# A change to a kernel

A Trainium2 kernel in raw Bass. Each change is traced through the code before it is run; then its result is given, and at the end why.

## The inputs

From the reference program:

~~~python
D_MODEL = 2048
BATCH = 1
SEQ = 128
DEPTH = 2
DEC_BATCH = 1
DEC_SEQ = 128
PAST_LEN = 128
GRID_W = 64
D_MIX = D_MODEL
HEAD_DIM = 128
N_HEADS = (D_MIX // 2) // HEAD_DIM
N_KV_HEADS = 2
GROUP = N_HEADS // N_KV_HEADS
D_ATTN = N_HEADS * HEAD_DIM
D_KV = N_KV_HEADS * HEAD_DIM
ROPE_THETA = 10000.0
Q_BLOCK = 128
D_CONV = D_MIX // 4
CONV_WIDTH = 3
D_RWKV = D_MIX // 4
RWKV_HEAD = 64
RWKV_HEADS = D_RWKV // RWKV_HEAD
DECAY_RANK = 32
A_RANK = 32
GATE_RANK = 96
D_RWKV_IN = 3 * D_RWKV + DECAY_RANK + A_RANK + GATE_RANK
D_IN = D_ATTN + 2 * D_KV + 3 * D_CONV + D_RWKV_IN
SPLIT_IN = [D_ATTN, D_ATTN + D_KV, D_ATTN + 2 * D_KV, D_ATTN + 2 * D_KV + D_CONV,
            D_ATTN + 2 * D_KV + 2 * D_CONV, D_ATTN + 2 * D_KV + 3 * D_CONV]
SPLIT_RWKV = [D_RWKV, 2 * D_RWKV, 3 * D_RWKV, 3 * D_RWKV + DECAY_RANK,
              3 * D_RWKV + DECAY_RANK + A_RANK]
D_FF = -(-(8 * D_MODEL) // (3 * 256)) * 256
N_MOD = 6
EPS = 1e-6
GN_EPS = 64e-5
def setup_inputs(seed: int = 0) -> dict:
    key = jax.random.key(seed)
    ks = jax.random.split(key, 32)
    def nrm(i, shape, scale):
        return jax.random.normal(ks[i], shape, jnp.float32) * scale
    L, D = DEPTH, D_MODEL
    return {
        'x_prompt': nrm(0, (BATCH, SEQ, D), 1.0),
        'x_sample': nrm(1, (DEC_BATCH, DEC_SEQ, D), 1.0),
        'cache_k': nrm(2, (DEC_BATCH, L, PAST_LEN, N_KV_HEADS, HEAD_DIM), 1.0),
        'cache_v': nrm(3, (DEC_BATCH, L, PAST_LEN, N_KV_HEADS, HEAD_DIM), 1.0),
        'state_rwkv': nrm(4, (DEC_BATCH, L, 2, RWKV_HEADS, RWKV_HEAD, RWKV_HEAD), 0.1),
        'c': nrm(5, (DEC_BATCH, D), 1.0),
        'c_ctx': nrm(6, (D,), 1.0),
        'w_ada': nrm(7, (L, D, N_MOD * D), D ** -0.5),
        'b_ada': nrm(8, (L, N_MOD * D), 0.01),
        'norm_g': 1.0 + nrm(9, (L, 4, D), 0.05),
        'w_in': nrm(10, (L, D, D_IN), D ** -0.5),
        'q_norm': 1.0 + nrm(11, (L, HEAD_DIM), 0.05),
        'k_norm': 1.0 + nrm(12, (L, HEAD_DIM), 0.05),
        'conv_w': nrm(13, (L, CONV_WIDTH, D_CONV), CONV_WIDTH ** -0.5),
        'rwkv_mu': 0.5 + nrm(14, (L, D_RWKV_IN), 0.1),
        'rwkv_w0': nrm(15, (L, 2, D_RWKV), 1.0),
        'rwkv_w_up': nrm(16, (L, 2, DECAY_RANK, D_RWKV), 0.1),
        'rwkv_a0': nrm(17, (L, 2, D_RWKV), 0.1),
        'rwkv_a_up': nrm(18, (L, 2, A_RANK, D_RWKV), 0.1),
        'rwkv_g_up': nrm(19, (L, GATE_RANK, D_RWKV), GATE_RANK ** -0.5),
        'rwkv_k_k': 0.85 + nrm(20, (L, D_RWKV), 0.02),
        'rwkv_k_a': 1.0 + nrm(21, (L, D_RWKV), 0.02),
        'rwkv_r_k': nrm(22, (L, RWKV_HEADS, RWKV_HEAD), 0.1),
        'rwkv_ln_g': 1.0 + nrm(23, (L, D_RWKV), 0.05),
        'rwkv_ln_b': nrm(24, (L, D_RWKV), 0.01),
        'w_out': nrm(25, (L, D_MIX, D), D_MIX ** -0.5),
        'w_gate': nrm(26, (L, D, D_FF), D ** -0.5),
        'w_up': nrm(27, (L, D, D_FF), D ** -0.5),
        'w_down': nrm(28, (L, D_FF, D), D_FF ** -0.5),
    }
def setup_inputs(seed=0):
    import zlib
    import numpy as np
    out = dict(_drawn_inputs(seed))
    spreads = {}
    factors = {'state_rwkv': 8.0, 'q_norm': 8.0, 'rwkv_ln_g': 6.694, 'rwkv_ln_b': 54.455}
    for name, (base, spread) in spreads.items():
        noise = np.random.default_rng([zlib.crc32(name.encode()), seed]).standard_normal(out[name].shape)
        drawn = base * np.exp(spread * noise) if base else spread * noise
        out[name] = __import__('jax').numpy.asarray(drawn.astype(out[name].dtype))
    for name, factor in factors.items():
        out[name] = (out[name] * factor).astype(out[name].dtype)
    return out
~~~

## The kernel

This version passes the check below. Parts that the changes do not touch are left out, as marked.

~~~python
from contextlib import ExitStack
import numpy as np
import concourse.bass as bass
from concourse import mybir
F32 = mybir.dt.float32
F32R = mybir.dt.float32r
U32 = mybir.dt.uint32
ALU = mybir.AluOpType
ACT = mybir.ActivationFunctionType
AX = mybir.AxisListType.X
P = 128
LAYERS = 2
D = 2048
KT = D // P
NW = 512
# ... lines 16 to 46 left out
Q_LAYER = Q_FFN + FF_TILES * 6
ADA_EARLY = 8
FFN_CHUNKS = 3 * CPT
C_ID, C_BO, C_BM, C_LV = 0, 128, 256, 384
# ... lines 51 to 58 left out
COL_MU, COL_W0, COL_A0, COL_KK, COL_KA, COL_RK, COL_LG, COL_LB, COL_CV = 0, 14, 22, 30, 34, 38, 42, 46, 50
# ... lines 60 to 62 left out
COLS = COL_B + 6 * KT
VSTEPS, FSTEPS = 68, 27
# ... lines 65 to 97 left out
def hybrid_trunk(nc, A, O):
    ctx = ExitStack()
    with ctx:
# ... lines 101 to 105 left out
        actH = sb("actH", [P, KT, 256], F32R)
        actL = sb("actL", [P, KT, 256], F32R)
# ... lines 108 to 112 left out
        col = sb("col", [P, COLS])
# ... lines 114 to 124 left out
        mixF = sb("mixF", [P, 12, 256])
# ... lines 126 to 128 left out
        bank = [ctx.enter_context(nc.psum_tensor(f"bank{i}", [P, NW], F32)) for i in range(8)]
        ident = con[:, C_ID:C_ID + P]
        blk1 = con[:, C_BO:C_BO + P]
# ... lines 132 to 147 left out
        with ExitStack() as ph:
            uT = sb("uT", [P, 14, 2, 130], F32, ph)
            with ExitStack() as ph2:
# ... lines 151 to 153 left out
                ksq = sb("ksq", [P, 2, P], F32, ph2)
                nrm = sb("nrm", [P, 2, P], F32, ph2)
# ... lines 156 to 162 left out
                E1 = sb("E1", [P, 2, 2, 129], F32, ph2)
                E2 = sb("E2", [P, 2, 2, 129], F32, ph2)
                amid = sb("amid", [P, 8], F32, ph2)
                kd = sb("kd", [P, 2, 2, P], F32, ph2)
                KR = sb("KR", [P, 2, 2, 2, P], F32, ph2)
                be = sb("be", [P, 2, 2, P], F32, ph2)
                ga = sb("ga", [P, 2, 2, P], F32, ph2)
# ... lines 170 to 173 left out
                rows3 = sb("rows3", [P, 2, NW], F32, ph2)
# ... lines 175 to 195 left out
        bg0 = kd
        CT = tmp3[:].rearrange("p n g t -> p (n g t)")[:, 0:8 * HALF].rearrange("p (d s t) -> p d s t", d=2, s=4)
        U = ga[:].rearrange("p d g t -> p (d g t)").rearrange("p (d s t) -> p d s t", d=2, s=4)
        Rs = sa_[:, 2:4].rearrange("p d g t -> p (d g) t")
        SA = be[:].rearrange("p d g t -> p (d g) t")
# ... lines 201 to 217 left out
        rr_v, rp_T = sem("rr_v"), sem("rp_T")
# ... lines 219 to 225 left out
        u_T, u_a, u_v, mix_hi = sem("u_T"), sem("u_a"), sem("u_v"), sem("mix_hi")
# ... lines 227 to 231 left out
        rw_bo, rw_bon, rw_bg, rw_bgT, rw_bgs = sem("rw_bo"), sem("rw_bon"), sem("rw_bg"), sem("rw_bgT"), sem("rw_bgs")
        rw_mA = sem("rw_mA")
        rw_bv, rw_lo = sem("rw_bv"), sem("rw_lo")
        rw_R, rw_Rs, rw_SA, rw_SAs = sem("rw_R"), sem("rw_Rs"), sem("rw_SA"), sem("rw_SAs")
        lv_X0, lv_C, lv_U, lv_Us, lv_XM, lv_X = (sem(n) for n in ("lv_X0", "lv_C", "lv_U", "lv_Us", "lv_XM", "lv_X"))
# ... lines 237 to 261 left out
        class Steps:
# ... lines 263 to 266 left out
            def mark(self, ins):
                ins.then_inc(self.s, 1)
                self.n += 1
            def sync(self):
                self.eng.wait_ge(self.s, self.base + self.n)
            def step(self, ins):
                self.mark(ins)
                self.sync()
            def end(self):
# ... lines 276 to 278 left out
        def col1(c):
            return col[:, c:c + 1]
        def dyn(ap, start, size):
            return ap[:, bass.ds(start, size)]
        block = ctx.enter_context(nc.Block())
        @block.sync
        def _(sp):
# ... lines 286 to 293 left out
            def load_tile(q, w, n0, width=NW):
                for c in range(CPT):
                    load(q, c, w[:, 2 * c:2 * c + 2, bass.ds(n0, width)], width)
            def load_down(q, w, j):
                for c in range(2 * OUT_TILES):
                    n0 = (c // 2) * NW
                    load(q, c, w[:, bass.ds(j * 4 + 2 * (c % 2), 2), n0:n0 + NW])
# ... lines 301 to 337 left out
        def _(act):
# ... lines 339 to 344 left out
            def tile_done(q):
                act.wait_ge(chunk_used, q * 4 + (CPT + SLOTS))
            def evac(q, out, b, width=NW):
                tile_done(q)
# ... lines 349 to 352 left out
            def norm(it, tf, sh):
                act.wait_ge(nt_m, it + 1)
                for b in range(8):
# ... lines 356 to 368 left out
                    act.activation(actH[:, 4 * kq:4 * kq + 4, g * P:(g + 1) * P],
                                   tf[:, b % 2].rearrange("p (k t) -> p k t", k=4), ACT.Copy).then_inc(nt_hi, 1)
            def parameters(l, part):
# ... lines 372 to 375 left out
                if part == 0:
# ... lines 377 to 382 left out
                if part == 1:
                    for c, name in ((COL_KK, "rwkv_k_k"), (COL_KA, "rwkv_k_a"), (COL_LG, "rwkv_ln_g"), (COL_LB, "rwkv_ln_b")):
                        put(prm[c:c + 4, 0, :], row(A[name][l]))
                if part == 2:
                    put(prm[COL_RK:COL_RK + 4, 0, :], A["rwkv_r_k"][l].rearrange("(r a) b -> r (a b)", a=2))
# ... lines 388 to 390 left out
                if part == 3:
# ... lines 392 to 396 left out
                if part == 4:
# ... lines 398 to 444 left out
            def heads_out(l, g):
                act.wait_ge(at_O, (l * 2 + g) * 2 + 1)
                act.activation(mixF[:, 0:4, g * P:(g + 1) * P], bank[6][:].rearrange("p (h t) -> p h t", h=4),
# ... lines 448 to 461 left out
            def rwkv(l):
# ... lines 463 to 465 left out
                for f in range(FT):
                    it = kept(act, l * FT + f)
                    qa = kept(act, l * Q_LAYER + Q_ADA2 + f * 8)
                    act.activation(wS[:], wla[:, :, bass.ds(f * P, P)], ACT.Copy)
                    act.activation(gS[:], wg[:, bass.ds(f * P, P)], ACT.Copy).then_inc(rw_stage, 1)
                    act.wait_ge(rw_lo, it + 1)
                    act.wait_ge(rw_lr, it + 1)
                    for d in range(2):
                        e = act.activation(sig[d], bank[1][:, d * 256:(d + 1) * 256], ACT.Sigmoid,
                                           bias=dyn(col, f + (COL_W0 + 4 * d), 1))
                    e.then_inc(rw_sig, 1)
                    for d in range(2):
                        e = act.activation(aa[d], bank[2][:, d * 256:(d + 1) * 256], ACT.Sigmoid,
                                           bias=dyn(col, f + (COL_A0 + 4 * d), 1))
                    e.then_inc(rw_aa, 1)
                    act.wait_ge(rw_ns, it + 1)
                    act.activation(ksq[:], nrm[:], ACT.Sqrt).then_inc(rw_rs, 1)
                    act.wait_ge(rw_VS, it + 1)
                    act.activation(Vt[:], bank[3][:, 0:256].rearrange("p (g c) -> p g c", g=2), ACT.Copy).then_inc(rw_Vt, 1)
                    act.wait_ge(rw_c, it + 1)
                    for d in range(2):
                        for g in range(2):
                            n = 2 * d + g
                            act.activation(E1[:, d, g], cs[:, d, g], ACT.Exp, bias=amid[:, n:n + 1], scale=-ALPHA)
                            e = act.activation(E2[:, d, g], cs[:, d, g], ACT.Exp, bias=amid[:, 4 + n:5 + n], scale=ALPHA)
                    e.then_inc(rw_E, 1)
                    part = bass.ds(f * 3, 3)
                    act.activation(actH[:, part], mixF[:, part], ACT.Copy).then_inc(mix_hi, 1)
                    act.wait_ge(rw_R, it + 1)
                    act.activation(Rs, bank[6][:].rearrange("p (n i) -> p n i", n=4), ACT.Copy).then_inc(rw_Rs, 1)
                    def levels(n, q, first=False):
                        for w in range(2):
# ... lines 498 to 506 stand in the diff
                    levels(it * (2 * LEVELS), qa + 2, first=True)
                    for v in range(1, LEVELS // 2):
                        levels(kept(act, it * (2 * LEVELS) + v * 4), kept(act, qa + 2 + v * 2))
                    for half, (done, said) in enumerate(((rw_S1, rw_S1s), (rw_SA, rw_SAs))):
                        act.wait_ge(done, it + 1)
                        for d in range(2):
                            hs = halves[d][half]
                            e = act.activation(SA[hs, 2 * d:2 * d + 2], bank[7][hs, 2 * d * P:(2 * d + 2) * P].rearrange(
                                "p (n i) -> p n i", n=2), ACT.Copy, scale=-1.0)
                        e.then_inc(said, 1)
                    act.wait_ge(rw_ST, it + 1)
                    act.activation(STs[:], bank[1][:, 0:2 * RH].rearrange("p (d j) -> p d j", d=2), ACT.Copy).then_inc(ST_v, 1)
                    act.wait_ge(ST_v, it + 1)
                    for d in range(2):
                        act.dma_start(O["new_rwkv"][0][l][d].rearrange("(f h) i j -> f (h i) j", h=2)[f],
                                      STs[:, d]).then_inc(st_out, 16)
                    if f == FT - 1:
                        hi(l * Q_LAYER + Q_WOUT, 0, 2)
                    act.wait_ge(rw_yc, it + 1)
                    act.activation(yy[1], yy[0], ACT.Square).then_inc(rw_y2, 1)
                    act.wait_ge(rw_vs, it + 1)
                    act.activation(yy[3], yy[2], ACT.Sqrt).then_inc(rw_vr, 1)
                    act.wait_ge(rw_o, it + 1)
                    act.activation(actH[:, bass.ds(f + 12, 1), :], yy[0].unsqueeze(1), ACT.Copy).then_inc(rw_hi, 1)
                    act.wait_ge(st_out, it * 32 + 32)
                    settle(act)
            def ffn(l):
                ql = l * Q_LAYER
                def gate(q, j):
                    tile_done(q)
# ... lines 537 to 584 left out
            for l in range(LAYERS):
                ql = kept(act, l * Q_LAYER)
                squares(xs, x)
                if l == 0:
                    for part in range(5):
                        parameters(l, part)
# ... lines 591 to 643 left out
        def _(pool):
# ... lines 645 to 652 left out
            for l in range(LAYERS):
                pool.wait_ge(sq_in, l * 8 + 2)
                settle(pool)
                pool.tensor_scalar(ms, ss, 1.0 / D, EPS, ALU.mult, ALU.add).then_inc(ms_in, 1)
# ... lines 657 to 677 left out
                for f in range(FT):
                    it = kept(pool, l * FT + f)
                    for h in range(2):
                        hs = slice(RH * h, RH * h + RH)
                        e = pool.tensor_copy(s0bd[hs, :, hs], s0all[hs, :, bass.ds(f, 1), :].rearrange("p d f j -> p (d f) j"))
# ... lines 683 to 702 left out
                    for d in range(2):
                        e = pool.tensor_tensor(X[:, d, :, HALF:P], CT[:, d], unit, ALU.add)
# ... lines 705 to 707 left out
                    for v in range(1, LEVELS):
                        n = kept(pool, it * (2 * LEVELS) + v * 2)
                        for d in range(2):
                            pool.wait_ge(lv_U, n + (d + 1))
                            settle(pool)
                            pool.tensor_tensor(CT[:, d], AC[:, d],
                                               con[:, bass.ds(v * HALF + C_LV, HALF)].unsqueeze(1).broadcast_to([P, 4, HALF]),
# ... lines 715 to 726 left out
        def _(pe):
            def mm(out, a, b, start=True, stop=True):
                return pe.matmul(out, a, b, start=start, stop=stop, skip_group_check=True)
            def gemm(s, banks, width=NW, normed=None, mixed=None):
                for c in range(CPT):
# ... lines 732 to 736 left out
                    for n in range(2):
                        k = 2 * c + n
                        for g in range(2):
                            out = bank[banks[g]][:, 0:width]
                            Hk, Lk = actH[:, k, g * P:(g + 1) * P], actL[:, k, g * P:(g + 1) * P]
                            mm(out, Hk, hiW[:, c % LEAD, n, 0:width], k == 0, False)
                            mm(out, Hk, loW[:, c % SLOTS, n, 0:width], False, False)
                            e = mm(out, Lk, hiW[:, c % LEAD, n, 0:width], False, k == KT - 1)
# ... lines 745 to 748 left out
            def ada_chunks(q, c0, c1, b, k0=None):
                for c in range(c0, c1):
                    pe.wait_ge(raw_full[c % SLOTS], q * 8 + 16 * (c // SLOTS + 1))
                    for n in range(2):
                        k = 2 * c + n if k0 is None else k0 + 2 * (c - c0) + n
                        strip = 32 * (k % 4)
                        e = mm(bank[b][strip:strip + 32, :], csR[:, 2 * k:2 * k + 32], rawW[:, c % SLOTS, n], k < 4, k >= KT - 4)
                    e.then_inc(chunk_used, 1)
            def turn_rows(rows, b):
                for j in range(4):
                    e = mm(bank[b][:, 2 * j:2 * j + 2], rows[:, j * P:(j + 1) * P], con[:, C_SELT:C_SELT + 2])
# ... lines 760 to 767 left out
            def residual(it, part):
                pe.wait_ge(rg_m, it + 1)
                for g in range(2):
                    for n in range(4):
                        for j in range(4):
                            e = mm(bank[4 * g + n][:, j * P:(j + 1) * P],
                                   modT[:, part, 4 * n + j, g:g + 1].broadcast_to([P, P]), ident)
# ... lines 775 to 785 left out
            def win(l, i0, i1):
                sl = l * S_LAYER
                for i in range(i0, i1):
# ... lines 789 to 795 left out
                    for n in range(2):
                        k = 2 * c + n
                        for g in range(2):
                            out = bank[2 * (t % 2) + g][:, 0:width]
                            Hk, Lk = actH[:, k, g * P:(g + 1) * P], actL[:, k, g * P:(g + 1) * P]
                            mm(out, Hk, hiW[:, i % LEAD, n, 0:width], k == 0, False)
                            mm(out, Hk, loW[:, i % SLOTS, n, 0:width], False, False)
                            e = mm(out, Lk, hiW[:, i % LEAD, n, 0:width], False, k == KT - 1)
# ... lines 804 to 824 left out
            def scores(l, g):
# ... lines 826 to 832 left out
                for h in range(NH):
                    e = mm(bank[4 + h // per][:, (h % per) * nk:(h % per) * nk + nk], qT[:, h], kT[:, h // 4, 0:nk])
# ... lines 835 to 844 left out
            def heads_out(l, g):
                it = l * 2 + g
                evacuated(l, 2)
                for v in range(NKV):
                    pe.wait_ge((at_pa, at_pv)[v], it + 1)
                    for k in range(g + 1):
                        V = proj[:, g, D_QK + v * HD:D_QK + (v + 1) * HD] if k == 0 else ctxv[:, v]
                        e = mm(bank[6 + v][:], V, pT[:, k, 4 * v:4 * v + 4].rearrange("p h t -> p (h t)"), k == 0, k == g)
# ... lines 853 to 890 left out
            def rwkv(l):
                pe.wait_ge(u_v, l * 3 + 3)
                settle(pe)
                for f in range(FT):
                    it = kept(pe, l * FT + f)
                    qa = kept(pe, l * Q_LAYER + Q_ADA2 + f * 8)
                    flat = lambda t: t.rearrange("p g t -> p (g t)")
                    ada_chunks(qa, 0, 8, 7)
# ... lines 899 to 901 left out
                    for d in range(2):
                        mm(bank[1][:, d * 256:(d + 1) * 256], wS[0:32, d], flat(xwa[0:32]))
                        mm(bank[2][:, d * 256:(d + 1) * 256], wS[32:64, d], flat(xwa[32:64]))
                    mm(bank[6][:, 0:256], gS[:], flat(xg[:])).then_inc(rw_lr, 1)
                    pe.wait_ge(rw_sq, it + 1)
                    mm(bank[0][:, 0:256], blk1, flat(ksq[:])).then_inc(rw_nrm, 1)
                    pe.wait_ge(rw_v, it + 1)
                    pe.wait_ge(rw_s0, it + 2)
                    for g in range(2):
                        pe.transpose(bank[3][:, g * P:(g + 1) * P], rkv[:, 2, g], ident)
                    for d in range(2):
                        e = pe.transpose(bank[3][:, 256 + d * P:256 + (d + 1) * P], s0bd[:, d], ident)
                    e.then_inc(rw_VS, 1)
                    pe.wait_ge(rr_v, it * 4 + 1)
                    ada_chunks(qa + 2, 0, 6, 7)
                    pe.wait_ge(rw_sig, it + 1)
                    for d in range(2):
                        pe.wait_ge(rw_kr, it * 2 + (d + 1))
                        if d == 1:
                            pe.wait_ge(rw_Vt, it + 1)
                            pe.wait_ge(rw_S0s, it + 1)
                        for m, left in enumerate((be, ga)):
                            if d == 1 and m == 1:
                                pe.wait_ge(rw_mA, it * 2 + 1)
                                settle(pe)
                            for g in range(2):
                                for h in range(2):
                                    hs = slice(RH * h, RH * h + RH)
                                    e = mm(bank[AB_BANK[d][m][h]][:, g * 256:(g + 1) * 256], left[hs, d, g],
                                           KR[hs, d, g].rearrange("p a t -> p (a t)"))
                        e.then_inc(rw_A, 1)
                    ada_chunks(qa + 2, 6, 8, 7)
                    pe.wait_ge(rw_m, it * 2 + 2)
                    for d in range(2):
                        for g in range(2):
                            n = 2 * d + g
                            if g == 1:
                                mm(bank[6][:, n * P:(n + 1) * P], KR[:, d, g, 0], S0s[:, d], True, False)
                            for h in range(2):
# ... lines 941 to 949 stand in the diff
                            for d in range(2):
                                pe.wait_ge(lv_C, n + (2 * w + d + 1))
                                pe.wait_ge(lv_X, n + (2 * w + d + 1))
                                settle(pe)
                                for s in range(4):
                                    for hs in halves[0]:
                                        e = mm(bank[d][hs, s * HALF:(s + 1) * HALF], CT[hs, d, s], X[hs, d, s, 0:HALF])
                                e.then_inc(lv_U, 1)
                            if w == 1 and first:
                                pe.wait_ge(lv_X0, it + 1)
                            for d in range(2):
                                if w == 0 and first:
                                    continue
                                pe.wait_ge(lv_Us, m + (2 * w + d - 1))
                                settle(pe)
                                for s in range(4):
                                    for hs in halves[0]:
                                        out = bank[2 + d][hs, s * P:(s + 1) * P]
                                        mm(out[:, 0:HALF], X[hs, d, s, HALF:P], U[hs, d, s])
                                        e = mm(out[:, HALF:P], U[hs, d, s], X[hs, d, s, HALF:P])
                                e.then_inc(lv_XM, 1)
# ... lines 971 to 983 stand in the diff
                        levels(it * (2 * LEVELS) + v * 4, it * (2 * LEVELS - 2) + v * 4, v, first=v == 0)
                    pe.wait_ge(rw_bgs, it + 1)
                    pe.wait_ge(lv_X, it * (2 * LEVELS) + (2 * LEVELS + 2))
                    for half, (ready, done) in enumerate(((rw_Rs, rw_S1), (rw_R2, rw_SA))):
                        pe.wait_ge(ready, it + 1)
                        settle(pe)
                        for g in range(2):
                            for h in range(2):
                                for d in range(2):
                                    n, hs = 2 * d + g, halves[d][half]
                                    e = mm(bank[7][hs, n * P + h * RH:n * P + (h + 1) * RH], X[hs, d, 2 * g + h, HALF:P],
                                           Rs[hs, n, h * RH:(h + 1) * RH])
                        e.then_inc(done, 1)
                        ada_chunks(qa + 6, 4 * half, 4 * half + 2, 3)
                        if half == 0:
# ... lines 999 to 1004 stand in the diff
                                    for d in range(2):
                                        n, (one, two) = 2 * d + g, halves[d]
                                        e = mm(bank[6][two, n * P + h * RH:n * P + (h + 1) * RH],
                                               AE[one, d, 2 * g + h, two], SA[one, n, h * RH:(h + 1) * RH])
                            e.then_inc(rw_W2, 1)
                            ada_chunks(qa + 6, 2, 4, 3)
                    pe.wait_ge(rw_SAs, it + 1)
                    for g in range(2):
                        if g == 1:
                            mm(bank[0][:, P:256], S0s[:, 0], KR[:, 0, 1, 1], True, False)
                            mm(bank[0][:, P:256], S0s[:, 1], KR[:, 1, 1, 1], False, False)
                        for h in range(2):
                            hs = slice(RH * h, RH * h + RH)
                            for d in range(2):
                                mm(bank[0][hs, g * P:(g + 1) * P], SA[:, 2 * d + g, hs], AE[:, d, 2 * g + h, P:256],
                                   g == 0 and d == 0, False)
                                e = mm(bank[0][hs, g * P:(g + 1) * P], Vt[:, g, hs], BF[:, d, 2 * g + h, P:256], False, d == 1)
                    e.then_inc(rw_Y, 1)
                    for d in range(2):
                        for h in range(2):
                            hs = slice(RH * h, RH * h + RH)
                            mm(bank[1][hs, d * RH:(d + 1) * RH], SA[:, 2 * d, hs], bgt[:, d, 0, hs], True, False)
                            e = mm(bank[1][hs, d * RH:(d + 1) * RH], Vt[:, 0, hs], bgt[:, d, 1, hs], False, True)
                    e.then_inc(rw_ST, 1)
                    ada_chunks(qa + 6, 6, 8, 3)
                    pe.wait_ge(rw_y, it + 1)
                    mm(bank[2][:, 0:256], blkm, yy[0]).then_inc(rw_mean, 1)
                    pe.wait_ge(rw_y2, it + 1)
                    mm(bank[2][:, 256:512], blkm, yy[1]).then_inc(rw_var, 1)
                    pe.wait_ge(rr_v, it * 4 + 4)
                    turn_rows(rows3[:, 1], 5).then_inc(rp_T, 1)
            def ffn(l):
# ... lines 1037 to 1043 left out
                def products(out, H, L, i, slot, first, last):
                    mm(out, H, hiW[:, i[0] % LEAD, i[1]], first, False)
                    mm(out, H, loW[:, slot, i[1]], False, False)
                    return mm(out, L, hiW[:, i[0] % LEAD, i[1]], False, last)
# ... lines 1048 to 1063 left out
                def block_with_ada(j):
                    for i in range(FFN_CHUNKS):
# ... lines 1066 to 1081 left out
                        for m in range(2):
                            for g in range(2):
                                if i < 2 * CPT:
                                    k, H, L, b, last = 2 * (i % CPT) + m, actH, actL, 2 * (i // CPT), KT - 1
# ... lines 1086 to 1177 left out
        def _(dve):
            S = Steps(dve, vsteps, VSTEPS)
            R = Steps(dve, fsteps, FSTEPS)
            TT, TS, STT = dve.tensor_tensor, dve.tensor_scalar, dve.scalar_tensor_tensor
            def lo(s, c0, c1, width=NW):
                for c in range(c0, c1):
                    dve.wait_ge(hi_ready, s * 4 + (c + 1))
                    slot = c % SLOTS
                    TT(loW[:, slot, :, 0:width], rawW[:, slot, :, 0:width], hiW[:, c % LEAD, :, 0:width].bitcast(F32),
                       ALU.subtract).then_inc(lo_ready, 1)
            def tile_done(q):
                dve.wait_ge(chunk_used, q * 4 + (CPT + SLOTS))
            def evac(q, out, b, width=NW):
                tile_done(q)
                dve.tensor_copy(out, bank[b][:, 0:width]).then_inc(evac_v, 1)
            mod = modT[:].rearrange("p m k g -> p (m k g)")
            def ada(q, i, a):
                for t in range(2):
                    qt = q + 2 * t
                    tile_done(qt)
                    dve.tensor_copy(rows1[:, t], bank[2 * t][:]).then_inc(rows_out, 1)
                for t in range(2):
                    dve.wait_ge(ada_post, a + (t + 1))
                    dve.tensor_copy(mod[:, bass.ds(i * 16 + 8 * t, 8)], bank[4 + t][:, 0:8])
            def scaled(it, xs):
                dve.wait_ge(sq_in, it * 4 + 2)
                TS(ms, ss, 1.0 / D, EPS, ALU.mult, ALU.add).then_inc(ms_in, 1)
                dve.wait_ge(rs_in, it * 2 + 1)
                for g in range(2):
                    TS(xs[:, g], x[:, g], rstd[:, g:g + 1], None, ALU.mult).then_inc(xs_in, 1)
            def norm(it, tf, sh, ng):
                bias = lambda p: col[:, COL_B + p * KT:COL_B + (p + 1) * KT].unsqueeze(2).broadcast_to([P, KT, 2])
                S.step(TT(modT[:, sh], modT[:, sh], bias(sh), ALU.add))
                S.step(TT(modT[:, sh + 1], modT[:, sh + 1], bias(sh + 1), ALU.add))
                S.step(TS(modT[:, sh + 1], modT[:, sh + 1], 1.0, None, ALU.add))
                TT(modT[:, sh + 1], modT[:, sh + 1],
                   col[:, COL_NG + ng * KT:COL_NG + (ng + 1) * KT].unsqueeze(2).broadcast_to([P, KT, 2]), ALU.mult).then_inc(nt_m, 1)
                dve.wait_ge(nt_m, it + 1)
                def low(b):
# ... lines 1217 to 1219 left out
                    TT(actL[:, a[0], a[1]], tf[:, b % 2].rearrange("p (k t) -> p k t", k=4),
                       actH[:, a[0], a[1]].bitcast(F32), ALU.subtract).then_inc(nt_lo, 1)
                for b in range(0, 8, 2):
# ... lines 1223 to 1226 left out
                    for j in range(4):
                        k = 4 * kq + j
                        e = TS(tf[:, 0, j * P:(j + 1) * P], bank[4 + b % 4][:, j * P:(j + 1) * P],
                               modT[:, sh + 1, k, 0:1], modT[:, sh, k, 0:1], ALU.mult, ALU.add)
# ... lines 1231 to 1233 left out
            def residual(it, part, ng):
                cols = lambda c: col[:, c:c + KT].unsqueeze(2).broadcast_to([P, KT, 2])
                S.step(TT(modT[:, part], modT[:, part], cols(COL_B + part * KT), ALU.add))
                TT(modT[:, part], modT[:, part], cols(COL_NG + ng * KT), ALU.mult).then_inc(rg_m, 1)
                dve.wait_ge(sq_in, it * 4 + 4)
                TS(ms, ss, 1.0 / D, EPS, ALU.mult, ALU.add).then_inc(ms_in, 1)
                dve.wait_ge(rs_in, it * 2 + 2)
                for g in range(2):
                    for n in range(4):
                        c = slice(n * NW, (n + 1) * NW)
                        dve.wait_ge(rg_T, it * 8 + (4 * g + n + 1))
                        S.mark(STT(xs[:, g, c], o[:, g, c], rstd[:, g:g + 1], bank[4 * g + n][:], ALU.mult, ALU.mult))
                    S.sync()
                    S.mark(TT(x[:, g], x[:, g], xs[:, g], ALU.add))
            def win(l, i0, i1):
                sl = l * S_LAYER
                for i in range(i0, i1):
# ... lines 1251 to 1253 left out
                    TT(loW[:, slot, :, 0:width], rawW[:, slot, :, 0:width], hiW[:, i % LEAD, :, 0:width].bitcast(F32),
                       ALU.subtract).then_inc(lo_ready, 1)
# ... lines 1256 to 1263 left out
            def head_squares(l):
                dve.wait_ge(evac_v, l * (WIN_TILES + OUT_TILES) + 5)
                dve.wait_ge(evac_s, l * (WIN_TILES + OUT_TILES) + 5)
                for g in range(2):
                    S.mark(TT((qc, qs)[g], raw_heads(g), raw_heads(g), ALU.mult))
                win(l, 28, 29)
                S.sync()
                for g in range(2):
                    S.mark(dve.tensor_reduce(qst[:, 64 + 10 * g:74 + 10 * g], (qc, qs)[g], AX, ALU.add))
                S.sync()
                TS(qst[:, 84:104], qst[:, 64:84], 1.0 / HD, EPS, ALU.mult, ALU.add).then_inc(at_ms, 1)
                win(l, 29, 31)
            def head_rows(l, g):
# ... lines 1277 to 1281 left out
                S.step(TT(qk[:], raw_heads(g), per_head(qst[:, 104 + 10 * g:114 + 10 * g], 10, HD), ALU.mult))
            def head_gains(l, g):
                S.mark(TT(qk[:, 0:NH], qk[:, 0:NH], qkw[:, 0:1].broadcast_to([P, NH, HD]), ALU.mult))
                return TT(qk[:, NH:], qk[:, NH:], qkw[:, 1:2].broadcast_to([P, NKV, HD]), ALU.mult)
            def rope_parts(l):
                table = lambda c: con[:, c:c + HD].unsqueeze(1).broadcast_to([P, 10, HD])
                S.mark(TT(qc, qk[:], table(C_COS), ALU.mult))
                for b in range(2):
                    part = lambda t, b: t.rearrange("p h (a b c) -> p h a b c", a=2, b=2)[:, :, :, b]
                    sin = con[:, C_SIN:C_SIN + HD].rearrange("p (a b c) -> p a b c", a=2, b=2)[:, :, b]
                    S.mark(TT(part(qs, b), part(qk[:], 1 - b), sin.unsqueeze(1).broadcast_to([P, 10, 2, 32]), ALU.mult))
            def rope_sum(l):
                S.sync()
                TT(qk[:], qc, qs, ALU.add).then_inc(at_qk, 1)
# ... lines 1296 to 1298 left out
            def maxima(l, g):
                nk = P if g == 0 else 2 * P
                per = NW // nk
                for b in range(NH // per):
                    dve.wait_ge(at_S, l * 6 + 2 * g + (b + 1))
                    S.mark(dve.tensor_reduce(qst[:, 30 + per * b:30 + per * (b + 1)],
                                             bank[4 + b][:].rearrange("p (h s) -> p h s", h=per), AX, ALU.max))
                S.sync()
                TS(qst[:, 40:48], qst[:, 30:38], -SCALE, None, ALU.mult).then_inc(at_mx, 1)
            def sums(l, g):
                nk = P if g == 0 else 2 * P
                dve.wait_ge(at_P, l * 2 + (g + 1))
                S.step(dve.reciprocal(qst[:, 56:64], qst[:, 48:56]))
# ... lines 1312 to 1317 left out
            def heads_out(l, g):
                dve.wait_ge(at_O, (l * 2 + g) * 2 + 2)
                dve.tensor_copy(mixF[:, 4:8, g * P:(g + 1) * P],
                                bank[7][:].rearrange("p (h t) -> p h t", h=4)).then_inc(at_ov, 1)
            def conv(l):
# ... lines 1323 to 1329 left out
                for f in range(4):
                    S.mark(TS(cv[:, f], mT[:, f, :, 0:128], col1(COL_CV + f), None, ALU.mult))
                win(l, 54, 55)
                for w in (1, 2):
                    S.sync()
                    for f in range(4):
                        S.mark(STT(cv[:, f], mT[:, f, :, w:w + 128], col1(COL_CV + 4 * w + f), cv[:, f], ALU.mult, ALU.add))
                    win(l, 54 + w, 55 + w)
                S.sync()
                for g in range(2):
                    dve.wait_ge(cv_T, l * 6 + (5 + g))
                    TT(mixF[:, 8:12, g * P:(g + 1) * P], cv[:, :, g], bank[4 + g][:].rearrange("p (f t) -> p f t", f=4),
# ... lines 1342 to 1346 left out
            def rwkv(l):
# ... lines 1348 to 1351 left out
                for n, (k, w, out) in enumerate(lr):
                    S.mark(TT(tmp3[0:w, n], uT[0:w, k, :, 0:128], uT[0:w, k, :, 2:130], ALU.add))
                S.sync()
                for n, (k, w, out) in enumerate(lr):
                    S.mark(TS(tmp3[0:w, n], tmp3[0:w, n], muh[0:w, k:k + 1], None, ALU.mult))
                S.sync()
                for n, (k, w, out) in enumerate(lr):
                    e = STT(out[:], uT[0:w, k, :, 1:129], omu[0:w, k:k + 1], tmp3[0:w, n], ALU.mult, ALU.add)
# ... lines 1360 to 1362 left out
                flat = lambda t: t.rearrange("p g t -> p (g t)")
                for f in range(FT):
                    it = kept(dve, l * FT + f)
                    qa = kept(dve, l * Q_LAYER + Q_ADA2 + f * 8)
                    R.start(it)
                    for n in range(3):
                        a = uT[:, bass.ds(f + 4 * n, 1)]
                        R.mark(TT(tmp3[:, n:n + 1], a[:, :, :, 0:128], a[:, :, :, 2:130], ALU.add))
                    R.sync()
                    for n in range(3):
                        R.mark(TS(tmp3[:, n], tmp3[:, n], dyn(muh, f + 4 * n, 1), None, ALU.mult))
                    R.sync()
                    for n in range(3):
                        a = uT[:, bass.ds(f + 4 * n, 1), :, 1:129].rearrange("p f g t -> p (f g) t")
                        e = STT(rkv[:, n], a, dyn(omu, f + 4 * n, 1), tmp3[:, n], ALU.mult, ALU.add)
                    e.then_inc(rw_v, 1)
                    dve.wait_ge(rw_v, it + 1)
                    r_, k_, v_ = (rkv[:, n] for n in range(3))
                    R.step(TS(kk[:], k_, dyn(col, f + COL_KK, 1), None, ALU.mult))
                    TT(ksq[:], kk[:], kk[:], ALU.mult).then_inc(rw_sq, 1)
                    tile_done(qa)
                    dve.tensor_copy(rows3[:, 0], bank[7][:]).then_inc(rr_v, 1)
                    R.mark(dve.memset(cs[:, :, :, 0:1], 0.0))
                    dve.wait_ge(rw_sig, it + 1)
                    for d in range(2):
                        for g in range(2):
                            R.mark(dve.tensor_tensor_scan(cs[:, d, g, 1:129], ones, sig[d][:, g * P:(g + 1) * P], 0.0,
                                                          ALU.mult, ALU.add))
                    dve.wait_ge(rw_nrm, it + 1)
                    TS(flat(nrm[:]), bank[0][:, 0:256], KK_EPS, None, ALU.add).then_inc(rw_ns, 1)
                    R.sync()
                    mid = cs[:, :, :, 64:65].rearrange("p d g o -> p d (g o)")
                    TS(amid[:, 0:4].rearrange("p (d g) -> p d g", d=2), mid, ALPHA, None, ALU.mult)
                    TS(amid[:, 4:8].rearrange("p (d g) -> p d g", d=2), mid, -ALPHA, None, ALU.mult).then_inc(rw_c, 1)
                    dve.wait_ge(rw_aa, it + 1)
                    for d in range(2):
                        R.mark(TS(flat(kd[:, d]), aa[d], dyn(col, f + COL_KA, 1), dyn(oka, f, 1), ALU.mult, ALU.add))
                    R.mark(dve.tensor_copy(flat(gT[:]), bank[6][:, 0:256]))
                    R.sync()
                    for d in range(2):
                        R.mark(TT(kd[:, d], kd[:, d], k_, ALU.mult))
                    dve.wait_ge(rw_rs, it + 1)
                    R.step(dve.reciprocal(ksq[:], ksq[:]))
                    R.step(TT(kk[:], kk[:], ksq[:], ALU.mult))
                    for d in range(2):
                        R.mark(TT(flat(be[:, d]), flat(kk[:]), aa[d], ALU.mult))
                    R.sync()
                    dve.wait_ge(rw_E, it + 1)
                    for d in range(2):
                        Ei, Ex, Ev = ((E1[:, d, :, 1:129], E1[:, d, :, 0:128], E2[:, d, :, 1:129]) if d == 0 else
                                      (E2[:, d, :, 0:128], E2[:, d, :, 1:129], E1[:, d, :, 0:128]))
                        TT(KR[:, d, :, 0], kk[:], Ex, ALU.mult)
                        TT(KR[:, d, :, 1], r_, Ei, ALU.mult)
                        TT(ga[:, d], kd[:, d], Ev, ALU.mult)
                        TT(be[:, d], be[:, d], Ev, ALU.mult).then_inc(rw_kr, 1)
                    dve.wait_ge(rw_Vt, it + 1)
# ... lines 1419 to 1424 stand in the diff
                            dve.wait_ge(ab_z, l + 1)
                        mask = con[:, C_TRI + d * 256:C_TRI + (d + 1) * 256].bitcast(U32).unsqueeze(1).broadcast_to([P, 2, 256])
                        settle(dve)
                        for m, (dst, done) in enumerate(((AE, rw_mA), (BF, rw_m))):
                            for h in range(2):
# ... lines 1430 to 1449 stand in the diff
                                if w == 0 and first:
                                    dve.wait_ge(lv_U, n + (d + 3))
                                    TT(X[:, d, :, 0:HALF], X[:, d, :, 0:HALF],
                                       bank[d][:, 0:4 * HALF].rearrange("p (s t) -> p s t", s=4), ALU.add).then_inc(lv_X, 1)
                                else:
# ... lines 1455 to 1460 stand in the diff
                    for v in range(LEVELS // 2):
                        levels(it * (2 * LEVELS) + v * 4, it * (2 * LEVELS - 2) + v * 4, v, first=v == 0)
                    tile_done(qa + 4)
                    dve.tensor_copy(rows3[:, 0], bank[4][:]).then_inc(rr_v, 1)
                    dve.wait_ge(rw_W2, it + 1)
                    for d in range(2):
                        two = halves[d][1]
                        e = TT(Rs[two, 2 * d:2 * d + 2], Rs[two, 2 * d:2 * d + 2],
                               bank[6][two, 2 * d * P:(2 * d + 2) * P].rearrange("p (n i) -> p n i", n=2), ALU.add)
                    e.then_inc(rw_R2, 1)
                    dve.wait_ge(rp_T, it * 4 + 3)
                    dve.tensor_copy(mod[:, bass.ds(f * 32 + 80, 8)], bank[5][:, 0:8])
                    y0, y1, y2, y3 = yy
                    dve.wait_ge(rw_Y, it + 1)
                    dve.tensor_copy(y0, bank[0][:, 0:256]).then_inc(rw_y, 1)
                    dve.wait_ge(rw_y, it + 1)
                    dve.wait_ge(rw_mean, it + 1)
                    TT(y0, y0, bank[2][:, 0:256], ALU.subtract).then_inc(rw_yc, 1)
                    tile_done(qa + 6)
                    dve.tensor_copy(rows3[:, 1], bank[3][:]).then_inc(rr_v, 1)
                    if f == FT - 1:
                        lo(l * S_LAYER + S_WOUT, 0, 2)
                    dve.wait_ge(rw_yc, it + 1)
                    dve.wait_ge(rw_var, it + 1)
                    TS(y2, bank[2][:, 256:512], GN_EPS, None, ALU.add).then_inc(rw_vs, 1)
                    dve.wait_ge(rw_vr, it + 1)
                    R.step(dve.reciprocal(y3, y3))
                    R.step(TT(y0, y0, y3, ALU.mult))
                    R.step(TS(y0, y0, dyn(col, f + COL_LG, 1), dyn(col, f + COL_LB, 1), ALU.mult, ALU.add))
                    R.step(TT(y0, y0, flat(nrm[:]), ALU.add))
                    TT(y0, y0, flat(gT[:]), ALU.mult).then_inc(rw_o, 1)
                    dve.wait_ge(rw_hi, it + 1)
                    TT(actL[:, bass.ds(f + 12, 1)], y0.unsqueeze(1), actH[:, bass.ds(f + 12, 1)].bitcast(F32),
                       ALU.subtract).then_inc(rw_lo, 1)
                    dve.wait_ge(rp_T, it * 4 + 4)
                    dve.tensor_copy(mod[:, bass.ds(f * 32 + 88, 8)], bank[5][:, 0:8])
                    R.end()
            def ffn(l):
                ql = l * Q_LAYER
                sl = l * S_LAYER
                def gate(q):
                    tile_done(q)
# ... lines 1503 to 1506 left out
                def up(q, j):
                    tile_done(q)
# ... lines 1509 to 1512 left out
                def turned(j):
                    for g in range(2):
                        dve.wait_ge(ff_hi, l * (2 * FF_TILES) + (j * 2 + (g + 1)))
                        TT(ffL[:, :, g * P:(g + 1) * P], bank[4 + g][:].rearrange("p (k t) -> p k t", k=4),
                           ffH[:, :, g * P:(g + 1) * P].bitcast(F32), ALU.subtract).then_inc(ff_lo, 1)
                def add_down(n):
                    for g in range(2):
                        out = o[:, g, n * NW:(n + 1) * NW]
                        e = TT(out, out, bank[(0 if n % 2 == 0 else 4) + g][:], ALU.add)
# ... lines 1522 to 1530 left out
                def low(j, i0, i1):
                    for i in range(i0, i1):
                        slot = place(l, j, i) % SLOTS
                        dve.wait_ge(hi_ready, (sl + S_FFN - 2 + 6 * j) * 4 + (i + 1))
                        TT(loW[:, slot], rawW[:, slot], hiW[:, i % LEAD].bitcast(F32), ALU.subtract).then_inc(lo_ready, 1)
# ... lines 1536 to 1596 left out
            for l in range(LAYERS):
# ... lines 1598 to 1604 left out
                S.step(dve.tensor_copy(col[:], bank[1][:, 0:COLS]))
                S.mark(TS(muh[:], col[:, COL_MU:COL_MU + 14], 0.5, None, ALU.mult))
                S.mark(TS(omu[:], col[:, COL_MU:COL_MU + 14], -1.0, 1.0, ALU.mult, ALU.add))
                S.step(TS(oka[:], col[:, COL_KA:COL_KA + 4], -1.0, 1.0, ALU.mult, ALU.add))
# ... lines 1609 to 1623 left out
                S.step(head_gains(l, 1))
# ... lines 1625 to 1672 left out
                S.end()
# ... lines 1674 to 1692 left out
~~~

## The check

Each version is built for the chip and then run in the instruction-level simulator with its race detector on. The run must end, and the outputs must be finite and agree with the reference within bounds. A version can fail by a data race, a semaphore race, a deadlock, NaN or inf, wrong values, a read of memory that it has not written, or a refusal by the build. The simulator fills memory that was never written with NaN and refuses most reads of bytes that still belong to an earlier tile.

## Change 1, to the kernel above

~~~diff
--- before.py
+++ after.py
@@ -498,9 +498,11 @@
                             for d in range(2):
                                 if w or not first:
                                     act.wait_ge(lv_U, n + (2 * w + d + 3))
+                                    if first and d == 0:
+                                        act.wait_ge(rw_bg, it + 1)
                                     act.activation(U[:, d], bank[d][:, 0:4 * HALF].rearrange("p (s t) -> p s t", s=4),
                                                    ACT.Copy).then_inc(lv_Us, 1)
-                            if w == 0 and first:
+                            if w == 1 and first:
                                 act.wait_ge(rw_bgT, it + 1)
                                 act.activation(bgt, bank[7][:].rearrange("p (d n j) -> p d n j", d=2, n=2),
                                                ACT.Copy).then_inc(rw_bgs, 1)
@@ -941,9 +943,6 @@
                                 e = mm(bank[6][:, n * P + h * RH:n * P + (h + 1) * RH], BF[:, d, 2 * g + h, 0:P],
                                        Vt[:, g, h * RH:(h + 1) * RH], g == 0, True)
                     e.then_inc(rw_R, 1)
-                    pe.wait_ge(rw_bo, it + 1)
-                    mm(bank[3][:, 0:256], blk1, flat(nrm[:])).then_inc(rw_bon, 1)
-                    pe.wait_ge(rw_bv, it + 1)
                     settle(pe)
                     def levels(n, m, v, first=False):
                         for w in range(2):
@@ -971,13 +970,16 @@
                             if w == 0 and v < 2:
                                 pe.wait_ge(rr_v, it * 4 + v + 1)
                                 turn_rows(rows3[:, v], 5).then_inc(rp_T, 1)
-                            if w == 0 and first:
+                            if w == 1 and first:
                                 pe.wait_ge(rw_bg, it + 1)
                                 pe.wait_ge(rr_v, it * 4 + 2)
                                 for d in range(2):
                                     for k in range(2):
                                         e = pe.transpose(bank[7][:, (2 * d + k) * P:(2 * d + k + 1) * P], bg0[:, d, k], ident)
                                 e.then_inc(rw_bgT, 1)
+                                pe.wait_ge(rw_bo, it + 1)
+                                pe.wait_ge(rw_Rs, it + 1)
+                                mm(bank[6][:, 0:256], blk1, flat(nrm[:])).then_inc(rw_bon, 1)
                             c0 = (0, 1, 2, 3, 4, 6, 8)[2 * v + w]
                             ada_chunks(qa + 4, c0, (0, 1, 2, 3, 4, 6, 8)[2 * v + w + 1], 4)
                     for v in range(LEVELS // 2):
@@ -999,6 +1001,7 @@
                             pe.wait_ge(rr_v, it * 4 + 3)
                             turn_rows(rows3[:, 0], 5).then_inc(rp_T, 1)
                             pe.wait_ge(rw_S1s, it + 1)
+                            pe.wait_ge(rw_bv, it + 1)
                             settle(pe)
                             for g in range(2):
                                 for h in range(2):
@@ -1419,6 +1422,9 @@
                     for d, mid in ((0, E2[:, 0, 1, 0:1]), (1, E1[:, 1, 1, 128:129])):
                         e = TS(S0s[:, d], bank[3][:, 256 + d * P:256 + (d + 1) * P], mid, None, ALU.mult)
                     e.then_inc(rw_S0s, 1)
+                    R.mark(TT(nrm[:], kd[:, 0], kd[:, 1], ALU.add))
+                    R.mark(TS(ksq[:], r_, dyn(col, f + COL_RK, 1), None, ALU.mult))
+                    R.sync()
                     for d in range(2):
                         dve.wait_ge(rw_A, it * 2 + (d + 1))
                         if d == 0:
@@ -1430,20 +1436,17 @@
                                 e = dve.copy_predicated(dst[:, d, h:4:2], mask,
                                                         bank[AB_BANK[d][m][h]][:].rearrange("p (g t) -> p g t", g=2))
                             e.then_inc(done, 1)
-                    part = bass.ds(f * 3, 3)
-                    dve.wait_ge(mix_hi, it + 1)
-                    TT(actL[:, part], mixF[:, part], actH[:, part].bitcast(F32), ALU.subtract)
-                    R.mark(TT(nrm[:], kd[:, 0], kd[:, 1], ALU.add))
-                    R.step(TS(ksq[:], r_, dyn(col, f + COL_RK, 1), None, ALU.mult))
-                    TT(nrm[:], nrm[:], ksq[:], ALU.mult).then_inc(rw_bo, 1)
-                    for d, end in ((0, E1[:, 0, 0, 128:129]), (1, E2[:, 1, 0, 0:1])):
-                        TS(bg0[:, d, 0], be[:, d, 0], end, None, ALU.mult)
-                        e = TS(bg0[:, d, 1], ga[:, d, 0], end, None, ALU.mult)
-                    e.then_inc(rw_bg, 1)
-                    dve.wait_ge(rw_bon, it + 1)
-                    TT(flat(nrm[:]), bank[3][:, 0:256], flat(v_), ALU.mult).then_inc(rw_bv, 1)
-                    tile_done(qa + 2)
-                    dve.tensor_copy(rows3[:, 1], bank[7][:]).then_inc(rr_v, 1)
+                    def end_state():
+                        for d, end in ((0, E1[:, 0, 0, 128:129]), (1, E2[:, 1, 0, 0:1])):
+                            TS(bg0[:, d, 0], be[:, d, 0], end, None, ALU.mult)
+                            e = TS(bg0[:, d, 1], ga[:, d, 0], end, None, ALU.mult)
+                        e.then_inc(rw_bg, 1)
+                    def bonus():
+                        TT(nrm[:], nrm[:], ksq[:], ALU.mult).then_inc(rw_bo, 1)
+                    def mixed_low():
+                        part = bass.ds(f * 3, 3)
+                        dve.wait_ge(mix_hi, it + 1)
+                        TT(actL[:, part], mixF[:, part], actH[:, part].bitcast(F32), ALU.subtract)
                     def levels(n, m, v, first=False):
                         for w in range(2):
                             for d in range(2):
@@ -1455,6 +1458,15 @@
                                     dve.wait_ge(lv_XM, m + (2 * w + d - 1))
                                     TT(X[:, d], X[:, d], bank[2 + d][:].rearrange("p (s t) -> p s t", s=4),
                                        ALU.add).then_inc(lv_X, 1)
+                            if w == 0 and first:
+                                end_state()
+                                bonus()
+                                tile_done(qa + 2)
+                                dve.tensor_copy(rows3[:, 1], bank[7][:]).then_inc(rr_v, 1)
+                            if w == 1 and first:
+                                mixed_low()
+                                dve.wait_ge(rw_bon, it + 1)
+                                TT(flat(nrm[:]), bank[6][:, 0:256], flat(v_), ALU.mult).then_inc(rw_bv, 1)
                             if w == 0 and v < 2:
                                 dve.wait_ge(rp_T, it * 4 + v + 1)
                                 dve.tensor_copy(mod[:, bass.ds(f * 32 + v * 8 + 64, 8)], bank[5][:, 0:8])
~~~

### Trace

1. The hunks in order.
 - ACT `levels`: at w=1, d=0 of the first call there is a new wait on `rw_bg` before the write of `U`. The copy of bank 7 into `bgt` moves from w=0 to w=1.
 - PE before `levels`: the `rw_bo` wait, the bonus matmul into bank 3 and the `rw_bv` wait are removed.
 - PE `levels`: the transposes into bank 7 move from w=0 to w=1. The bonus matmul follows them, now into bank 6 after `rw_bo` and `rw_Rs`.
 - PE half 0: a new `rw_bv` wait before the W2 matmuls.
 - DVE after `S0s`: `nrm` = kd0+kd1 and `ksq` = r·rk are formed earlier.
 - DVE before `levels`: the remaining block becomes `end_state`, `bonus` and `mixed_low`; the `rows3[:, 1]` copy and the `rw_bv` product leave that place.
 - DVE `levels`: `end_state`, `bonus` and the `rows3[:, 1]` copy run after level 0; `mixed_low` and the `rw_bv` product, reading bank 6, run after level 1.

2. ACT and the alias `U = ga[:]...`. `end_state` reads `ga[:, d, 0]`, and now does so inside the levels. Can ACT overwrite `ga` first? The guard `if w or not first` makes the first `U` write happen at w=1, d=0, and there `first and d == 0` holds, so `act.wait_ge(rw_bg, it + 1)` precedes it. `rw_bg` is raised by the last of the four products. The four are in one DVE queue, which the Trainium skill's tensor-engine page describes as strict FIFO, and the increment is on the final one. The d=1 write follows the same wait on ACT. Later calls have `first=False` and come later still. PE reads `ga` only in the AB products, which precede `rw_A`. Closed by the new wait.

3. The level counts, it=0. DVE at level 0 waits `lv_U` for n+(d+3), that is 3 and 4. ACT at level 1 waits 2+d+3, that is 5 and 6. Pool for v=1 waits 2+d+1, also 3 and 4, before it replaces `CT`. These agree if the semaphore starts from 2, and PE's final wait `2 * LEVELS + 2` for `lv_X` has the same offset of 2. `lv_Us` and `lv_XM` use m+(2w+d-1): 1 and 2 at level 1, with ten per trip for `2 * LEVELS - 2`. The change alters none of these counts.

4. A cycle in the new order? One trip:
 - PE runs level 0 and raises `lv_U`; it skips XM, turns `rows3[:, 0]` (`rr_v` 1 was raised long before) and runs one ada chunk.
 - DVE takes `lv_U`, adds into `X`, runs `end_state` (`rw_bg`) and `bonus` (`rw_bo`), passes `tile_done(qa + 2)` since those chunks precede the levels on PE, and raises `rr_v` 2. Then it waits `rp_T` 1, which PE has raised already or raises without needing DVE.
 - PE level 1 needs `lv_X` from DVE level 0, raises `lv_U`, then waits `lv_Us`. ACT needs that `lv_U` and `rw_bg`; both come.
 - PE raises `lv_XM`, then waits `rw_bg`, `rr_v` 2, `rw_bo` and `rw_Rs`. The first three come from DVE after level 0; the last comes from ACT before its `levels` call. It raises `rw_bgT` and `rw_bon`.
 - ACT issues both `U` copies before waiting `rw_bgT`. DVE issues both level-1 adds before `mix_hi` and `rw_bon`. Neither blocks what PE needs.
 - Levels 2 to 5 have no new wait. At half 0, PE waits `rw_bv`, which DVE raised after level 1.
 The last trip, f=3, is the same with offsets. No cycle.

5. Bank 6 for the bonus. Before it, PE writes R there and ACT reads all 512 columns into `Rs`, raising `rw_Rs`. PE waits for `rw_Rs` before `mm(bank[6][:, 0:256], blk1, flat(nrm[:]))`, so R is not lost and ACT does not collide. DVE's earlier `gT` read of bank 6 precedes the `rw_m` that PE waits for before R. DVE then reads `bank[6][:, 0:256]` after `rw_bon`. The next PE write to bank 6 is W2, now behind `pe.wait_ge(rw_bv, it + 1)`. The R product opened column groups with `start=True`, and `first_mm` on the bonus clears bits of a bank whose R sums are complete; each W2 matmul also starts by default, so nothing accumulates onto bonus data. The Trainium skill's PSUM page asks for guarding by bank and quadrant, and these waits do so. Closed.

6. Bank 3 and the removed PE waits. XM at level 1, d=1, writes bank 3, and the old `rw_bv` wait no longer precedes it. What else was read there? `Vt` by ACT and `S0s` by DVE: PE waits `rw_Vt` and `rw_S0s` during the AB products. Any AB result is read before `rw_m` reaches it*2+2, which PE waits for before R. The bonus no longer touches bank 3. Banks 0 and 1, written at level 0: the `rw_ns` read of bank 0 comes earlier in DVE's queue than the copies behind `rw_m`, and the sigmoid reads of bank 1 are behind `rw_sig`. The start-up of `CT` and of the first half of `X` is carried by `lv_C` and left-out Pool lines; that part cannot be checked line by line.

7. Bank 7. It holds ada `qa + 2` until `rows3[:, 1]` is copied. The transposes wait `rr_v` for it*4+2, which is exactly that copy: count 1 is `rows3[:, 0]`, 2 is this one, 3 follows the levels, 4 is the `qa + 6` copy. ACT reads after `rw_bgT`, and PE waits `rw_bgs` before S1 rewrites bank 7. `turn_rows(rows3[:, 1])` at v=1, w=0 waits the same count 2, and DVE waits `rp_T` 2 after it. The previous contents of `rows3[:, 1]` were consumed by the `rp_T` it*4 wait ending the prior trip. Closed.

8. Early `nrm` and `ksq`. Is an old reader still active? ACT's `Sqrt` reads `nrm` and writes `ksq`; DVE has waited `rw_rs`. PE's read of `ksq` is behind `rw_nrm`. The reciprocal and the `kk` product were both `R.step`, so synced, and the two `kd` products were marked before those syncs. The Vector page warns that the DRAIN does not make a same-engine read-after-write safe; here `R.sync()` waits for both new results well before `bonus` multiplies them. Marks: old one mark plus one step, new two marks, so `FSTEPS` 27 is undisturbed.

9. `bg0 = kd`. `end_state` overwrites `kd`. Its last reader, the `nrm` sum, was synced in step 8, and the `ga` products come earlier still. PE reads `bg0` after `rw_bg`. `be` is replaced through `SA` only after S1, which PE issues after all levels and after `rw_bgs`. E1 and E2 are rewritten by ACT only on the next trip under those names; other aliases are in left-out lines.

10. `nrm`, `v_` and `mixed_low`. PE reads `nrm` after `rw_bo`; DVE overwrites it in place only after `rw_bon`. The next reader is the final `y0` addition, several synced steps later. `v_` is `rkv[:, 2]`; the printed aliases put U, CT, SA and Rs on ga, tmp3, be and sa_, none of them rkv. The product has one PSUM input and one SBUF input, 256 columns each, which VectorE may take. `mixed_low` waits `mix_hi` itself, and its output precedes the `rw_lo` increment in the same queue.

11. `bgt` is written later than before. Its readers are the ST products, after `rw_bgs`. A later write could only harm data placed on the same bytes between levels 0 and 1; the definition is left out, while the printed writes there go to U, X, CT, `rows3`, `mod`, `nrm` and bg0.

12. Weighing: no fault appears in the printed lines. The riskiest new access is ACT's write of `U` over `ga` while `end_state` still needs it, closed by `act.wait_ge(rw_bg, it + 1)`. Next is bank 6, closed by `rw_Rs` before and `rw_bv` after. What remains is unseen aliases and start-up lines. The forecast is a pass.

Verdict before the run: it passes the check (chance of passing: 87 in 100).

### Result

The version passed the check. It also gave the right result on a Trainium2 chip.

## Why change 1 passed

A near version failed with a data race:

~~~text
RaceCondition: Single-core race (core 0)
WRITE(ga) without proper synchronization with prior op READ(ga) which is DVE instruction #253, but this WRITE is only synchronized with DVE instructions through #250.
Prior Instruction I-22020 : DVE TensorScalarPtr out=[dt.float32@kd_set+128:[[512, 128], [1, 128]]] in=[dt.float32@ga_set:[[512, 128], [1, 128]], dt.float32@E1_set+128:[[516, 128], [1, 1]]] op0=AluOpType.mult reverse0=False op1=AluOpType.bypass reverse1=False apply_transpose=False is_tensor_scalar_addr=False is_scalar_tensor_tensor=False is_tensor_tensor_scan=False negate_second_output=False 
[cut]
~~~

From that version to this one:

~~~diff
--- before.py
+++ after.py
@@ -499,4 +499,6 @@
                                 if w or not first:
                                     act.wait_ge(lv_U, n + (2 * w + d + 3))
+                                    if first and d == 0:
+                                        act.wait_ge(rw_bg, it + 1)
                                     act.activation(U[:, d], bank[d][:, 0:4 * HALF].rearrange("p (s t) -> p s t", s=4),
                                                    ACT.Copy).then_inc(lv_Us, 1)
~~~

The easiest place to break is the byte sharing between `U` and `ga`. The alias `U = ga[:]...` puts `U[:, d]` on the 256 columns of `ga[:, d]`. The change moves the products in `end_state()`, two of which read `ga[:, d, 0]`, to after DVE's level-0 adds.

ACT's first write of `U` follows `act.wait_ge(lv_U, n + (2 * w + d + 3))`. That `lv_U` increment rests on PE's `lv_X` wait, so on DVE's level-0 add for d=0, which precedes `end_state()`. It says nothing about the products after it.

The new `act.wait_ge(rw_bg, it + 1)` before the d=0 write closes this. `rw_bg` is raised by the last of the four products, and the later d=1 write follows the same wait.

The near version differs only by lacking that wait. Its message names a WRITE(ga) synchronized with DVE only through #250, while the READ(ga) is #253: a multiply of `ga_set` by `E1_set+128` into `kd_set+128`. That is `TS(bg0[:, d, 1], ga[:, d, 0], end, None, ALU.mult)` at d=0. The writer's line is cut; it is likely ACT's copy into `U[:, 0]`.

The rule, from the message and the code: a write needs a wait that covers another engine's last read of the same bytes, under either name.

The trace in hindsight. The forecast was right. Step 2 decided it: it found the `U`/`ga` overlap, and the near version's race is what it asked about. The counts hold: 5 and 6 for ACT's `lv_U` waits, 1 and 2 for `lv_Us`, ten per trip for `2 * LEVELS - 2`, and `rr_v` 1 to 4 in order.

Steps 6, 9 and 11 rested partly on left-out lines: the start of `CT` and `X`, other aliases, and the place of `bgt`. The simulator pass settles these for the checker's run, and the stated right result on the chip settles them for that run. The bank 6 waits `rw_Rs` and `rw_bv` closed step 5 by the code; no version without either is shown here.

To carry over. When a change moves a read of a buffer past the point where another engine reuses its bytes under another name, check that the reuser waits on a semaphore whose increment covers the moved read, which the chain it waited on before may not do.
